# A change to a kernel

A Trainium2 kernel in raw Bass. Each change is traced through the code before it is run; then its result is given, and at the end why.

## The inputs

From the reference program:

~~~python
D_MODEL = 1024
BATCH = 1
SEQ = 256
DEPTH = 1
N_META = 16
S5_GROUP = 16
S5_GROUPS = 32
S5_WIDTH = S5_GROUP * S5_GROUPS
S5_STATE = 64
DT_MIN = 0.001
DT_MAX = 0.1
HG_HEADS = 4
HG_HEAD_DIM = 128
HG_WIDTH = HG_HEADS * HG_HEAD_DIM
CHUNK = 64
N_BRANCH = 2
IN_WIDTH = S5_WIDTH + 4 * HG_WIDTH + N_BRANCH * D_MODEL
IN_SPLITS = (S5_WIDTH, S5_WIDTH + HG_WIDTH, S5_WIDTH + 2 * HG_WIDTH,
             S5_WIDTH + 3 * HG_WIDTH, S5_WIDTH + 4 * HG_WIDTH)
N_EXPERTS = 32
TOP_K = 4
D_EXPERT = D_MODEL
SWIGLU_ALPHA = 1.702
SWIGLU_LIMIT = 7.0
MOE_BLOCK = 256
EPS = 1e-6
kernel_name = "hybrid_s5_hgrn2_moe_meta"
~~~

The reference program's inputs, by name, type and shape:

~~~text
x: float32 [1, 256, 1024]
meta_tokens: float32 [16, 1024]
norm1_gain: float32 [1, 1024]
w_in: float32 [1, 1024, 4608]
s5_lambda_re: float32 [1, 32, 64]
s5_lambda_im: float32 [1, 32, 64]
s5_log_dt: float32 [1, 32]
s5_b_re: float32 [1, 32, 64, 16]
s5_b_im: float32 [1, 32, 64, 16]
s5_c_re: float32 [1, 32, 16, 64]
s5_c_im: float32 [1, 32, 16, 64]
s5_d: float32 [1, 32, 16]
s5_w_glu: float32 [1, 512, 512]
hgrn_lb_logits: float32 [2, 512]
hgrn_norm_gain: float32 [1, 512]
w_branch_s5: float32 [1, 512, 1024]
w_branch_hgrn: float32 [1, 512, 1024]
w_out: float32 [1, 1024, 1024]
norm2_gain: float32 [1, 1024]
w_router: float32 [1, 1024, 32]
b_router: float32 [1, 32]
w_gate_up: float32 [1, 32, 1024, 2048]
b_gate_up: float32 [1, 32, 2048]
w_down: float32 [1, 32, 1024, 1024]
b_down: float32 [1, 32, 1024]
final_norm_gain: float32 [1024]
~~~

## The kernel

This version passes the check below. Parts that the changes do not touch are left out, as marked.

~~~python
from contextlib import ExitStack
import numpy as np
import concourse.bass as bass
from concourse import mybir
F32 = mybir.dt.float32
I32 = mybir.dt.int32
U32 = mybir.dt.uint32
ALU = mybir.AluOpType
ACT = mybir.ActivationFunctionType
AX = mybir.AxisListType.X
P = 128
META, SEQ = 16, 256
TOK = META + SEQ
D = 1024
KD = D // P
W5 = 512
KW = W5 // P
HEADS = 4
STATES = 32 * 64
ST = STATES // P
# ... lines 21 to 33 stand in the diff
MAGIC = 1.5 * 2.0 ** 23
TWO_PI = 6.2831850
GELU_C = 2 * 0.7978845608028654
C_ID, C_TRI, C_MASK = 0, P, 2 * P
C_T = C_MASK + len(LEVELS) * 64
C_IE = C_T + TOK
C_IS = C_IE + E
C_GC = C_IS + SLOTS
# ... lines 42 to 44 left out
C_ALL = C_SEL + META
def shape_constants():
# ... lines 47 to 55 left out
    c[:, C_T:C_T + TOK] = np.arange(TOK)
    c[:, C_IE:C_IE + E] = np.arange(E)
    c[:, C_IS:C_IS + SLOTS] = np.arange(SLOTS)
# ... lines 59 to 62 left out
    c[:, C_SEL:C_SEL + META] = p[:, None] % 32 == np.arange(META)
    return c
def build(nc, a, out):
    with ExitStack() as ctx:
        def sb(name, shape, dt=F32):
# ... lines 68 to 81 stand in the diff
        zero_c = sb("zero_c", [P, 4])
        rout = sb("rout", [P, 1400])
        ix = sb("ix", [P, TT, 8], U32)
        idx = sb("idx", [1, ITEMS + 4], I32)
        def at(t, lo, *dims):
            n = int(np.prod(dims))
            v = t[:, lo:lo + n]
            if len(dims) == 1:
                return v
            names = "abcd"[:len(dims)]
            return v.rearrange("p (%s) -> p %s" % (" ".join(names), " ".join(names)),
                               **{k: d for k, d in zip(names, dims)})
        ringf = ring[:, :, :].rearrange("p a b -> p (a b)")
        ident = cst[:, C_ID:C_ID + P]
        tri = cst[:, C_TRI:C_TRI + P]
# ... lines 97 to 118 stand in the diff
        absf = at(ringf, B0 + 2 * NT, NT)
        frac = [at(ringf, B0 + (3 + i) * NT, NT) for i in range(2)]
        sinT = [at(ringf, B0 + (5 + i) * NT, NT) for i in range(2)]
        cosT = [at(ringf, B0 + (7 + i) * NT, NT) for i in range(2)]
        rot = [at(ringf, B0 + (9 + i) * NT, NT) for i in range(4)]
        zre = at(ringf, B0 + 13 * NT, NT)
        zim = at(ringf, B0 + 14 * NT, NT)
        xre = [at(ringf, B0 + (15 + i) * NT, NT) for i in range(2)]
        xim = [at(ringf, B0 + (17 + i) * NT, NT) for i in range(2)]
        H0 = B0 + 19 * NT
        bre = at(ringf, H0, ST, 16)
        bim = at(ringf, H0 + 256, ST, 16)
        bb = [at(ringf, H0 + 512 + 256 * i, ST, 16) for i in range(4)]
# ... lines 132 to 134 left out
        xs = at(ringf, H0 + 4096, D)
        xs2 = at(ringf, H0 + 5120, D)
        v_parts = xs[:, 0:W5]
        pool_rot = [at(ringf, H0 + 6144 + i * NT, NT) for i in range(2)]
        M0 = B0
        y5 = at(ringf, M0, KW, SEQ)
        yt = at(ringf, M0 + 1024, KW, SEQ)
        g5 = at(ringf, M0 + 2048, KW, SEQ)
        fT = at(ringf, M0 + 3072, KW, TOK)
        sg = at(ringf, M0 + 4160, KW, SEQ)
        bc = at(ringf, M0 + 5184, 1024)
        kc = at(ringf, M0 + 6208, 1024)
        dec = at(ringf, M0 + 7232, 1024)
        qk = at(ringf, M0 + 8256, 1024)
        stot = at(ringf, M0 + 9280, 8, P)
        tmpl = at(ringf, M0 + 10304, 8, 64)
        qe = at(ringf, M0 + 3072, 1024)
        dgs = at(ringf, M0 + 1024, 1024)
        kh = at(ringf, M0 + 10816, KW, 144)
        eb = at(ringf, M0 + 1024, 1024)
        khT = at(ringf, M0 + 4160, KW, P)
# ... lines 156 to 164 stand in the diff
        w_b5 = at(w_mix, 2048, KW, D)
# ... lines 166 to 172 stand in the diff
        up = at(w_mix, 6144, 512)
        ysl = at(w_mix, 6656, 512)
# ... lines 175 to 187 stand in the diff
        mx = [rout[:, 320 + 8 * t:328 + 8 * t] for t in range(TT)]
        nmx = [rout[:, 336 + t:337 + t] for t in range(TT)]
        den = [rout[:, 338 + t:339 + t] for t in range(TT)]
        ixf = [rout[:, 340 + 4 * t:344 + 4 * t] for t in range(TT)]
# ... lines 192 to 197 stand in the diff
        slT = rout[0:E, 640:640 + SEQ]
        wtT = rout[0:E, 896:896 + SEQ]
        islot = at(rout, 1152, TT, ITEMS + 2)
        iwt = at(rout, 1256, TT, ITEMS + 2)
        slot, wt = ([table[:, t, 0:E] for t in range(TT)] for table in (islot, iwt))
        s = {}
        for n in """consts xload0 xload1 meta rows s5rows bload cload glu_w branch5_w branchh_w out_w expert_rows
                    router_w router_b lastgain win0 win1 out_stored
                    ones_set xs_ready turned_x xnT_ready turned_m
                    rows_turned s5rows_turned s5cols_ready s5r_exp s5r_ang s5r_sin s5r_v
# ... lines 208 to 211 left out
                    eb_in eb_out kh_in kh_exp kh_ready kh_turned khT_ready st_mm st1_ready stot_ready
                    qe_ready o_mm o2_ready ms_mm yh_ready y5_ready gate_sig br_mm mrg_ready wo_mm
                    x2_ready logit_mm logits_in exped mask_ready
# ... lines 215 to 239 stand in the diff
            for t in range(TT):
                sp.dma_start(x[:, t, :], x_d[:, t, :]).then_inc(s["xload%d" % t], 16)
            sp.dma_start(xm[:, :], a["meta_tokens"]).then_inc(s["meta"], 16)
            pr = lambda n, k: a[n].rearrange("l (k p) -> (l k) p", p=P)
            sp.dma_start(prow[0:8, :], pr("norm1_gain", 8)).then_inc(s["rows"], 16)
# ... lines 245 to 250 stand in the diff
                    sp.wait_ge(s["proj"], 1 + max(q for q, tile in enumerate(PROJ) if tile[0] == n - 2))
                g = GROUPS[n]
                sp.dma_start(win[n % 2], win_d[:, :, g * 512:(g + 1) * 512]).then_inc(s["win%d" % (n % 2)], 16)
# ... lines 254 to 256 left out
                    sp.dma_start(w_b5, a["w_branch_s5"].rearrange("l (k p) n -> p (l k) n", p=P)).then_inc(s["branch5_w"], 16)
                if n == 5:
                    sp.dma_start(w_bh, a["w_branch_hgrn"].rearrange("l (k p) n -> p (l k) n", p=P)).then_inc(s["branchh_w"], 16)
# ... lines 260 to 316 stand in the diff
            sp.wait_ge(s["out_stored"], 16 * TT)
        @block.gpsimd
        def _(pool):
            nc.gpsimd.memset(ones[:, :], 1.0).then_inc(s["ones_set"], 1)
            z = slice(META, TOK)
            for i in range(ST):
# ... lines 323 to 328 left out
                nc.gpsimd.tensor_tensor(out=pool_rot[1][:, z], in0=zim[:, z], in1=cosT[i % 2][:, z], op=ALU.mult)\
                    .then_inc(s["pool_turned"], 1)
# ... lines 331 to 342 stand in the diff
            def link(ins):
                n_ach[0] += 1
                ins.then_inc(s["ach"], 1)
                act.wait_ge(s["ach"], n_ach[0])
            def f(o, i, fn, **k):
                return nc.scalar.activation(o, i, fn, **k)
            act.dma_start(cst[:, :], a["shape_consts"]).then_inc(s["consts"], 16)
            act.dma_start(s5r[:, 0, :], a["s5_lambda_re"].rearrange("l (i g) p -> (l i) (g p)", g=2)).then_inc(s["s5rows"], 16)
            act.dma_start(s5r[:, 1, :], a["s5_lambda_im"].rearrange("l (i g) p -> (l i) (g p)", g=2)).then_inc(s["s5rows"], 16)
            act.dma_start(small[0:ST, 0:2], a["s5_log_dt"].rearrange("l (i g) -> (l i) g", g=2)).then_inc(s["s5rows"], 16)
# ... lines 353 to 356 left out
            def root(n, v):
                act.wait_ge(s["var_in"], n)
                f(v, v, ACT.Sqrt).then_inc(s["root_out"], 1)
            for t in range(TT):
                root(1 + t, small[:, 4 + t:5 + t])
            root(3, small[0:META, 8:9])
            act.wait_ge(s["s5rows"], 48)
            f(small[0:ST, 2:4], small[0:ST, 0:2], ACT.Exp).then_inc(s["s5r_exp"], 1)
            act.wait_ge(s["s5r_v"], 1)
            f(s5r[:, 4, :], s5r[:, 2, :], ACT.Exp).then_inc(s["s5r_exp"], 1)
            act.wait_ge(s["s5r_ang"], 1)
            f(s5r[:, 6, :], s5r[:, 5, :], ACT.Sin, scale=TWO_PI).then_inc(s["s5r_sin"], 1)
            f(s5r[:, 7, :], s5r[:, 5, :], ACT.Sin, scale=TWO_PI / 2).then_inc(s["s5r_sin"], 1)
# ... lines 370 to 384 left out
            def proj_copy(dst, rows=P):
# ... lines 386 to 388 left out
                f(dst, ps[n % 2][0:rows, 0:dst.free_size()], ACT.Copy).then_inc(s["proj_free"], 1)
# ... lines 390 to 411 left out
            f(yt, yt, ACT.Sigmoid, scale=GELU_C).then_inc(s["gelu_sig"], 1)
            act.wait_ge(s["acol"], 1)
            f(small[:, 20:24], small[:, 16:20], ACT.Sigmoid, scale=-1.0).then_inc(s["acol"], 1)
            f(fT, kT, ACT.Sigmoid).then_inc(s["f_sig"], 1)
            f(sg, qT, ACT.Sigmoid).then_inc(s["q_sig"], 1)
# ... lines 417 to 424 left out
            f(yt, ogT[:, :, :], ACT.Sigmoid).then_inc(s["og_sig"], 1)
            act.wait_ge(s["f_ready"], 1)
            f(bT, fT, ACT.Ln).then_inc(s["logf"], 1)
# ... lines 428 to 440 left out
            def gate_sigmoids(b):
                f(gates[:, 4 * b:4 * b + 4, :], gates[:, 4 * b:4 * b + 4, :], ACT.Sigmoid).then_inc(s["gate_sig"], 1)
# ... lines 443 to 445 left out
            for b in range(2):
                f(o2[:, 512 * b:512 * b + 512], ps[4 + b][:, :], ACT.Square).then_inc(s["o2_ready"], 1)
# ... lines 448 to 451 left out
            for t in range(TT):
                for b in range(2):
                    act.wait_ge(s["sum_turned"], 2 * t + b + 1)
                    f(sumT[:, 4 * b:4 * b + 4, t * P:(t + 1) * P], ps[4 + 2 * t + b][:, :].rearrange("p (a n) -> p a n", a=4),
                      ACT.Copy).then_inc(s["sumT_ready"], 1)
                root(4 + t, small[:, 32 + t:33 + t])
                act.wait_ge(s["inv_ready"], t + 1)
                f(x2[:, t, :], x[:, t, :], ACT.Identity, scale=small[:, 34 + t:35 + t]).then_inc(s["x2_ready"], 1)
# ... lines 460 to 465 stand in the diff
                act.wait_ge(s["ct_mm"], w + 1)
                f(ctr, ps[5][:, 0:SEQ], ACT.Copy).then_inc(s["ct_ready"], 1)
            with act.Fori(0, n_items) as w:
# ... lines 469 to 474 stand in the diff
            root(6, small[:, 40:41])
            root(7, small[:, 41:42])
        @block.tensor
        def _(pe):
            def mm(o, l, r, start, stop):
                return nc.tensor.matmul(o, l, r, start=start, stop=stop, skip_group_check=True)
            def tr(o, i, n=P):
                return nc.tensor.transpose(o, i, ident[0:n, 0:n])
            def keep_warm(n, bank=5):
                for _ in range(n):
                    mm(ps[bank][:, 0:P], ones[:, :], ones[:, :], True, True)
            pe.wait_ge(s["ones_set"], 1)
            keep_warm(30, 7)
# ... lines 488 to 493 stand in the diff
                    last = tr(ps[2 * t + k // 4][:, (k % 4) * P:(k % 4 + 1) * P], (xs, xs2)[t][:, k * P:(k + 1) * P])
                last.then_inc(s["turned_x"], 1)
            pe.wait_ge(s["xs_ready"], 3)
            for k in range(KD):
                last = tr(ps[5][:, k * META:(k + 1) * META], xmn[:, k * P:(k + 1) * P], META)
            last.then_inc(s["turned_m"], 1)
            n_proj = [0]
            def proj_tile(n, m):
                q = n_proj[0]
                n_proj[0] += 1
                if (n, m) == SUM_PARTS:
                    pe.wait_ge(s["proj_free"], PROJ.index((V_GROUP, 2)) + 1)
                    mm(ps[q % 2][0:META, :], cst[:, C_SEL:C_SEL + META], v_parts, True, True).then_inc(s["proj"], 1)
# ... lines 507 to 512 left out
                for k in range(KD):
                    if g == V_GROUP and m == 2:
                        last = mm(ps[q % 2][32 * (k % 4):32 * (k % 4 + 1), :], xnT[:, k, 0:32], win[n % 2][:, k, :],
# ... lines 516 to 531 left out
            def y_of(i):
# ... lines 533 to 537 left out
                mm(o, blk[:, 3, t, r:r + 32], xim[i % 2][:, META:TOK], False, True).then_inc(s["ysum"], 1)
# ... lines 539 to 618 left out
            def branch(br, b):
                w, y = ((w_b5, y5), (w_bh, yh))[br]
                for j in range(2):
# ... lines 622 to 625 left out
                    last.then_inc(s["br_mm"], 1)
# ... lines 627 to 639 left out
            last.then_inc(s["inv_mm"], 1)
# ... lines 641 to 646 left out
            def times_w_out(t, b):
                for k in range(KD):
                    if t == 0 and b == 0 and k % 2 == 0:
                        pe.wait_ge(s["mrg_ready"], k // 2 + 1)
# ... lines 651 to 664 left out
            def turn_logits(t):
                pe.wait_ge(s["parts_ready"], t + 1)
                tr(ps[4 + 2 * t][:, 0:P], lgq[:, t, :]).then_inc(s["logit_mm"], 1)
# ... lines 668 to 683 left out
            mm(ps[0][:, 0:E], tri, mask[0], True, True)
            mm(ps[1][:, 0:E], tri, mask[1], True, False)
            mm(ps[1][:, 0:E], ones[:, :], mask[0], False, True)
            for t in range(TT):
                last = mm(ps[2][0:E, 0:1], mask[t], ones[:, 0:1], t == 0, t == TT - 1)
# ... lines 689 to 691 left out
            for t in range(TT):
                tr(ps[7][0:E, t * P:(t + 1) * P], slot[t])
                last = tr(ps[7][0:E, (2 + t) * P:(3 + t) * P], wt[t])
            last.then_inc(s["tr_mm"], 1)
# ... lines 696 to 708 stand in the diff
                for t in range(TT):
                    last = tr(ps[5][:, t * P:(t + 1) * P], pickw[:, t, :, :].rearrange("p a b -> p (a b)"))
                last.then_inc(s["ct_mm"], 1)
# ... lines 712 to 725 stand in the diff
                o = ps[6][:, P * t:P * (t + 1)]
                mm(o[:, 0:EXTRA], slT[:, t * P:(t + 1) * P], further, True, False)
# ... lines 728 to 778 stand in the diff
            V = nc.vector
            def link(ins):
                n_dch[0] += 1
                ins.then_inc(s["dch"], 1)
                dve.wait_ge(s["dch"], n_dch[0])
            def tt(o, i0, i1, op):
                return V.tensor_tensor(out=o, in0=i0, in1=i1, op=op)
            def ts(o, i, s1, s2, op0, op1=None):
                return V.tensor_scalar(o, i, s1, s2, op0, op1) if op1 is not None else V.tensor_scalar(o, i, s1, None, op0)
            def stt(o, i0, sc, i1, op0, op1):
                return V.scalar_tensor_tensor(out=o, in0=i0, scalar=sc, in1=i1, op0=op0, op1=op1)
            def wide(col, n):
                return col.unsqueeze(2).to_broadcast([col.shape[0], col.shape[1], n])
# ... lines 792 to 794 left out
            link(V.memset(zero_c[:, 1:2], float(np.float32(np.pi / 2))))
            for t in range(TT):
                dve.wait_ge(s["xload%d" % t], 16)
                link(V.tensor_tensor_reduce((xs, xs2)[t], x[:, t, :], x[:, t, :], 1.0, 0.0, MU, AD, small[:, 4 + t:5 + t]))
                ts(small[:, 4 + t:5 + t], small[:, 4 + t:5 + t], 1.0 / D, EPS, MU, AD).then_inc(s["var_in"], 1)
            for t in range(TT):
                dve.wait_ge(s["root_out"], t + 1)
                link(V.reciprocal(small[:, 6 + t:7 + t], small[:, 4 + t:5 + t]))
                ts((xs, xs2)[t], x[:, t, :], small[:, 6 + t:7 + t], None, MU).then_inc(s["xs_ready"], 1)
            dve.wait_ge(s["meta"], 16)
            link(V.tensor_tensor_reduce(xmn, xm[:, :], xm[:, :], 1.0, 0.0, MU, AD, small[0:META, 8:9]))
            ts(small[0:META, 8:9], small[0:META, 8:9], 1.0 / D, EPS, MU, AD).then_inc(s["var_in"], 1)
            dve.wait_ge(s["root_out"], 3)
# ... lines 808 to 814 stand in the diff
                for b in range(2):
                    tt(xnT[:, 4 * b:4 * b + 4, META + t * P:META + (t + 1) * P],
                       ps[2 * t + b][:, :].rearrange("p (a n) -> p a n", a=4), wide(gain1[:, 4 * b:4 * b + 4], P), MU)
            dve.wait_ge(s["turned_m"], 1)
            tt(xnT[:, :, 0:META], ps[5][:, 0:KD * META].rearrange("p (a n) -> p a n", a=KD), wide(gain1, META), MU)\
                .then_inc(s["xnT_ready"], 1)
            R = lambda j: s5r[:, j, :]
            R2 = lambda j: s5r[:, j, :].rearrange("p (g n) -> p g n", g=2)
            dt2 = wide(small[0:ST, 2:4], 64)
# ... lines 824 to 826 left out
            link(ts(R(6), R(3), float(1 / (2 * np.pi)), MAGIC, MU, AD))
            link(ts(R(6), R(6), MAGIC, None, SU))
            c1 = 6.28125
            c2 = float(np.float32(2 * np.pi - c1) // 2 ** -19 * 2 ** -19)
            c3 = float(2 * np.pi - c1 - c2)
            for c in (c1, c2, c3):
                link(stt(R(3), R(6), -c, R(3), MU, AD))
            link(ts(R(5), R(3), float(1 / (2 * np.pi)), 0.5, MU, ALU.min))
            ts(R(5), R(5), -0.5, None, ALU.max).then_inc(s["s5r_ang"], 1)
# ... lines 836 to 856 left out
            V.tensor_copy(s5c[:, :, :], ps[7][:, 0:4 * ST].rearrange("p (a n) -> p a n", a=4)).then_inc(s["s5cols_ready"], 1)
# ... lines 858 to 919 left out
            dve.wait_ge(s["ysum"], ST)
# ... lines 921 to 927 left out
            tt(small[:, 16:20], pcol[:, 20:24], pcol[:, 16:20], SU).then_inc(s["acol"], 1)
# ... lines 929 to 931 left out
            tt(qT, qT, sg, MU).then_inc(s["kq_ready"], 1)
            dve.wait_ge(s["acol"], 2)
# ... lines 934 to 942 left out
            V.tensor_copy(kc.rearrange("p (a n) -> p a n", a=KW), kT[:, :, META:TOK]).then_inc(s["kq_ready"], 1)
# ... lines 944 to 957 left out
            V.tensor_copy(bc.rearrange("p (a n) -> p a n", a=KW), bT[:, :, META:TOK]).then_inc(s["eb_in"], 1)
# ... lines 959 to 970 left out
            tt(kh, kh, kT[:, :, 0:META + P], MU).then_inc(s["kh_ready"], 1)
            dve.wait_ge(s["eb_out"], 1)
            tt(qe, eb, qT.rearrange("p a b -> p (a b)"), MU).then_inc(s["qe_ready"], 1)
# ... lines 974 to 1014 left out
            for b in range(2):
                dve.wait_ge(s["o2_ready"], b + 1)
                last = tt(orn[:, 512 * b:512 * b + 512], ps[4 + b][:, :],
                          ogT[:, 2 * b:2 * b + 2, :].rearrange("p a b -> p (a b)"), MU)
            last.then_inc(s["og_used"], 1)
            def merge(br, b):
                dve.wait_ge(s["gate_sig"], 2 * br + 2)
                dve.wait_ge(s["br_mm"], 8 * br + 2 * b + 2)
# ... lines 1023 to 1028 left out
            tt(dgs.rearrange("p (a n) -> p a n", a=8), wide(rms[:, 8:16], P), ident.unsqueeze(1).to_broadcast([P, 8, P]), MU)\
                .then_inc(s["diag_ready"], 1)
            merge(0, 1)
            dve.wait_ge(s["inv_mm"], 1)
            for b in range(2):
                tt(yh[:, 2 * b:2 * b + 2, :], orn[:, 512 * b:512 * b + 512].rearrange("p (a n) -> p a n", a=2),
                   ps[6 + b][:, :].rearrange("p (a n) -> p a n", a=2), MU).then_inc(s["yh_ready"], 1)
            for b in range(2, 4):
                merge(0, b)
            for b in range(4):
# ... lines 1039 to 1044 stand in the diff
            def second_norm(t):
                link(V.tensor_tensor_reduce(x2[:, t, :], x[:, t, :], x[:, t, :], 1.0, 0.0, MU, AD, small[:, 32 + t:33 + t]))
                ts(small[:, 32 + t:33 + t], small[:, 32 + t:33 + t], 1.0 / D, EPS, MU, AD).then_inc(s["var_in"], 1)
                dve.wait_ge(s["root_out"], 4 + t)
# ... lines 1049 to 1056 left out
            tt(wrt, wrt, wide(gain2, E), MU).then_inc(s["wrt_ready"], 1)
# ... lines 1058 to 1076 left out
            for t in both:
                ts(nmx[t], mx[t][:, 0:1], -1.0, None, MU).then_inc(s["logits_in"], 1)
# ... lines 1079 to 1091 left out
            for t in both:
                ts(wt[t], ex[t], den[t], None, MU)
            dve.wait_ge(s["rank_mm"], 1)
            link([stt(slot[t], mask[t], 4096.0, ps[t][:, 0:E], MU, AD) for t in both][-1])
            for t in both:
                last = ts(slot[t], slot[t], -4096.0, None, AD)
# ... lines 1098 to 1101 left out
            link(ts(cx, cnt, float(SLOTS), None, ALU.is_gt))
            for j in (2, 3):
                ins = stt(cx, cnt, float(SLOTS * j), cx, ALU.is_gt, AD)
                if j == 2:
                    link(ins)
            ins.then_inc(s["cnt_ready"], 1)
            V.memset(neg, -float(SLOTS))
# ... lines 1109 to 1160 stand in the diff
                stt(up, up, 1.0, gt, AD, MU).then_inc(s["w_up"], 1)
                dve.wait_ge(s["w_up"], w + 1)
                dve.wait_ge(s["gate_sg"], w + 1)
# ... lines 1164 to 1171 stand in the diff
                        last = ts(pickw[:, t, h, :], iota_s, islot[:, t, bass.ds(w, 1)], iwt[:, t, bass.ds(w, 1)],
                                  ALU.is_equal, MU)
# ... lines 1174 to 1182 stand in the diff
                link(V.tensor_tensor_reduce(x2[:, t, :], x[:, t, :], x[:, t, :], 1.0, 0.0, MU, AD, small[:, 40 + t:41 + t]))
                ts(small[:, 40 + t:41 + t], small[:, 40 + t:41 + t], 1.0 / D, EPS, MU, AD).then_inc(s["var_in"], 1)
                dve.wait_ge(s["root_out"], 6 + t)
                link(V.reciprocal(small[:, 42 + t:43 + t], small[:, 40 + t:41 + t]))
                stt(x2[:, t, :], x[:, t, :], small[:, 42 + t:43 + t], fgain, MU, MU).then_inc(s["w_last"], 1)
_INS = ["x", "meta_tokens", "norm1_gain", "w_in", "s5_lambda_re", "s5_lambda_im", "s5_log_dt", "s5_b_re",
        "s5_b_im", "s5_c_re", "s5_c_im", "s5_d", "s5_w_glu", "hgrn_lb_logits", "hgrn_norm_gain", "w_branch_s5",
        "w_branch_hgrn", "w_out", "norm2_gain", "w_router", "b_router", "w_gate_up", "b_gate_up", "w_down",
        "b_down", "final_norm_gain"]
def kernel(**inputs):
# ... lines 1193 to 1201 left out
    out = nc.dram_tensor("out_0", (1, SEQ, D), F32, kind="ExternalOutput").ap()
# ... lines 1203 to 1205 left out
~~~

## The check

Each version is built for the chip and then run in the instruction-level simulator with its race detector on. The run must end, and the outputs must be finite and agree with the reference within bounds. A version can fail by a data race, a semaphore race, a deadlock, NaN or inf, wrong values, a read of memory that it has not written, or a refusal by the build. The simulator fills memory that was never written with NaN and refuses most reads of bytes that still belong to an earlier tile. The race detector takes semaphore waits and drains, with what follows from them, as order. Queue order serves between TensorE's matmuls and transposes, except in the row-tile case below; on another engine it does not order a compute instruction's write after an earlier compute instruction's read, whatever the distance. It also counts as data races, when nothing orders them, two engines on one PSUM bank and 32-partition quadrant, reads included; two matmuls from different row tiles of one tiling mode into one bank and quadrant; and two Pool instructions in which different Q7 cores both read or both write the same 16 partitions, the cores being counted from each operand's start partition. A wait on an engine's compute instruction covers its earlier compute instructions. Most reads of SBUF or PSUM bytes last written under another tensor's name are refused, padding included.

## Change 1, to the kernel above

~~~diff
--- before.py
+++ after.py
@@ -21,13 +21,15 @@
 TT = SEQ // P
 E = 32
 TOPK = 4
-LATE = 5
 SLOTS = 64
 EXTRA = 16
 ITEMS = E + EXTRA
-PIECES = 12
-DOWN = PIECES - KD
-PC = 2048
+UP, DOWN = 4, 2
+PIECES = UP + DOWN
+PC = 4096
+PLACES = 8
+ROUND = 4
+HOME = [2, 4, 5, 7, 3, 6, 0, 1]
 EPS = 1e-6
 LIMIT = 7.0
 LEVELS = [64, 32, 16, 8, 4, 2, 1]
@@ -68,14 +70,15 @@
             return ctx.enter_context(nc.sbuf_tensor(name, shape, dt))
         def sem(name):
             return ctx.enter_context(nc.semaphore(name))
-        ring = sb("ring", [P, PIECES + DOWN, PC])
+        ring = sb("ring", [P, PLACES, PC])
         cst = sb("cst", [P, C_ALL])
         x = sb("x", [P, TT, D])
         gates = sb("gates", [P, 2 * KD, SEQ])
         w_mix = sb("w_mix", [P, 10240])
         ones = sb("ones", [P, P])
         prow = sb("prow", [32, P])
-        pcol = sb("pcol", [P, 32])
+        grow = sb("grow", [4, 2 * P])
+        pcol = sb("pcol", [P, 40])
         s5c = sb("s5c", [P, 4, ST])
         small = sb("small", [P, 64])
         rms = small[:, 48:64]
@@ -97,22 +100,23 @@
         steps = cst[:, C_T:C_T + TOK]
         iota_e = cst[:, C_IE:C_IE + E]
         iota_s = cst[:, C_IS:C_IS + SLOTS]
-        L0 = PIECES * PC
+        L0 = 6 * PC
         xnT = at(ringf, L0, KD, TOK)
         uT = at(ringf, L0 + 2176, KW, TOK)
-        v_a = at(ringf, L0 + 3264, TT, W5)
-        v_m = ringf[0:META, L0 + 4288:L0 + 4288 + W5]
-        ogT = at(ringf, L0 + 4800, KW, SEQ)
-        blk = at(ringf, L0 + 5824, 4, 4, P)
+        v_m = ringf[0:META, L0 + 3264:L0 + 3264 + W5]
+        L1 = 7 * PC
+        v_a = at(ringf, L1, TT, W5)
+        ogT = at(ringf, L1 + 1024, KW, SEQ)
+        blk = at(ringf, L1 + 2048, 4, 4, P)
         win = [at(ringf, s * 4096, KD, 512) for s in range(2)]
-        qT = at(ringf, 4 * PC, KW, SEQ)
-        kT = at(ringf, 4 * PC + 1024, KW, TOK)
-        bT = at(ringf, 4 * PC + 2112, KW, TOK)
-        xmn = ringf[0:META, 4 * PC:4 * PC + D]
-        xm = ringf[0:META, 4 * PC + 1024:4 * PC + 1024 + D]
-        s5r = at(ringf[0:ST], 4 * PC + 2112, 8, P)
-        s5q = at(ringf[0:ST], 4 * PC + 3136, 3, P)
-        B0 = 6 * PC
+        qT = at(ringf, 2 * PC, KW, SEQ)
+        kT = at(ringf, 2 * PC + 1024, KW, TOK)
+        bT = at(ringf, 2 * PC + 2112, KW, TOK)
+        xmn = ringf[0:META, 2 * PC:2 * PC + D]
+        xm = ringf[0:META, 2 * PC + 1024:2 * PC + 1024 + D]
+        s5r = at(ringf[0:ST], 2 * PC + 2112, 8, P)
+        s5q = at(ringf[0:ST], 2 * PC + 3136, 3, P)
+        B0 = 3 * PC
         NT = TOK
         turns = at(ringf, B0, NT)
         rnd = at(ringf, B0 + NT, NT)
@@ -156,9 +160,9 @@
         khTm = ringf[0:META, M0 + 4672:M0 + 4672 + W5]
         st0 = at(ringf, M0 + 5184, KW, P)
         st1 = at(ringf, M0 + 5696, KW, P)
-        o2 = at(ringf, M0 + 7232, 1024)
-        yh = at(ringf, M0 + 8256, KW, SEQ)
-        orn = at(ringf, M0 + 6208, 1024)
+        o2 = at(w_mix, 0, 1024)
+        yh = at(w_mix, 0, KW, SEQ)
+        orn = at(w_mix, 1024, 1024)
         w_out = at(ringf, 0, KD, D)
         mrg = at(ringf, L0, KD, SEQ)
         w_glu = at(w_mix, 0, KW, W5)
@@ -166,7 +170,8 @@
         w_bh = at(w_mix, 6144, KW, D)
         x2 = at(w_mix, 0, TT, D)
         sumT = at(w_mix, 2048, KD, SEQ)
-        xgT = at(w_mix, 4096, KD, SLOTS)
+        xgT = at(w_mix, 4096, 2, 2, 2, SLOTS)
+        xgS = at(w_mix, 8576, 512)
         hT = at(w_mix, 4608, 4, 2, SLOTS)
         gt = at(w_mix, 5120, 512)
         sgm = at(w_mix, 5632, 512)
@@ -175,13 +180,12 @@
         ctr = at(w_mix, 7168, SEQ)
         pick = at(w_mix, 7424, TT, SLOTS)
         pickw = at(w_mix, 7552, TT, 2, SLOTS)
-        ohb = at(w_mix, 7808, SLOTS)
+        ohb = w_mix[0:2 * E, 7808:7808 + SLOTS]
         wrt = at(w_mix, 9472, KD, E)
         brt = w_mix[:, 9728:9728 + E]
         lgq = at(w_mix, 9760, TT, P)
         gatesf = gates[:, :, :].rearrange("p a b -> p (a b)")
-        bgu = gatesf[:, 0:2 * D]
-        bdn = gatesf[:, 2 * D:3 * D]
+        bgu = gatesf[0:2 * E, 0:2 * D]
         fgain = gatesf[:, 3 * D:4 * D]
         ps = [ctx.enter_context(nc.psum_tensor(f"ps{i}", [P, 512], F32)) for i in range(8)]
         lg, ex, mask = ([rout[:, 64 * j + 32 * t:64 * j + 32 * t + E] for t in range(TT)] for j in range(3))
@@ -192,6 +196,8 @@
         cnt, cx, first = (rout[0:E, 348 + j:349 + j] for j in range(3))
         neg = rout[0:E, 352:352 + P]
         oh = rout[0:E, 480:480 + ITEMS + 2]
+        oh_up = rout[E:2 * E, 480:480 + ITEMS + 2]
+        oh_both = rout[0:2 * E, 480:480 + ITEMS + 2]
         ohc = rout[0:E, 530:530 + EXTRA]
         j3 = rout[0:E, 578:626]
         half = rout[0:1, 626:628]
@@ -215,25 +221,25 @@
                     rank_mm slot_ready tr_mm cnt_ready start_mm oh_ready item_mm idx_ready
                     rms_out ohb_used mixed sum_turned sumT_ready wrt_ready inv_ready count_ready og_used xim5 pool_turned parts_mm parts_ready diag_ready inv_mm
                     pick_ready gathered xg_ready gate_in gate_sg h_done
-                    ct_mm ct_ready ysl_ready comb0 comb1 added0 added1 piece_used w_last
-                    acol dch ach w_gate w_up pad_zero ohb_ready h_turned hT_ready w_pickw var_in root_out""".split():
+                    ct_mm ct_ready ysl_ready comb0 comb1 added0 added1 piece_used w_last xgs_ready xg_turned
+                    grow_in grow_turned down_bias
+                    acol dch ach w_gate w_up ohb_ready h_turned hT_ready w_pickw var_in root_out""".split():
             s[n] = sem(n)
-        landed = [sem(f"landed{i}") for i in range(PIECES)]
+        landed = [sem(f"landed{i}") for i in range(PLACES)]
         x_d = a["x"].rearrange("b (t p) d -> p (b t) d", p=P)
         win_d = a["w_in"].rearrange("l (k p) n -> p (l k) n", p=P)
-        gu_d = a["w_gate_up"].rearrange("l e (k p) n -> p (l e k) n", p=P)
-        dn_d = a["w_down"].rearrange("l e (k p) n -> p (l e k) n", p=P)
+        gu_d = a["w_gate_up"].rearrange("l e (i p j) n -> p (l e i) (j n)", i=UP, p=P)
+        dn_d = a["w_down"].rearrange("l e (i p q) n -> p (l e i) (q n)", i=DOWN, p=P)
         GROUPS = [0, 2, 1, 3, 4, 5, 6, 7, 8]
         NG = len(GROUPS)
         V_GROUP = 3
         SUM_PARTS = (NG, 0)
         PROJ = [(n, m) for n in range(NG) for m in range(3 if GROUPS[n] == V_GROUP else 4)]
         PROJ.insert(PROJ.index((V_GROUP + 1, 1)), SUM_PARTS)
-        def up_piece(q, e, i):
-            q.dma_start(ring[:, i:i + 1, :], gu_d[:, bass.ds(e * KD + i, 1), :]).then_inc(landed[i], 16)
-        def down_piece(q, e, j, place):
-            q.dma_start(ring[:, bass.ds(place * DOWN + (KD + j), 1), :].rearrange("p a (c n) -> p (a c) n", c=2),
-                        dn_d[:, bass.ds(e * KD + 2 * j, 2), :]).then_inc(landed[KD + j], 16)
+        def load_piece(q, e, r):
+            i, place = r % PIECES, r % PLACES
+            src = gu_d[:, bass.ds(e * UP + i, 1), :] if i < UP else dn_d[:, bass.ds(e * DOWN + (i - UP), 1), :]
+            q.dma_start(ring[:, HOME[place]:HOME[place] + 1, :], src).then_inc(landed[place], 16)
         block = ctx.enter_context(nc.Block())
         @block.sync
         def _(sp):
@@ -245,6 +251,7 @@
             sp.dma_start(prow[8:16, :], pr("norm2_gain", 8)).then_inc(s["rows"], 16)
             sp.dma_start(prow[16:24, :], pr("hgrn_lb_logits", 8)).then_inc(s["rows"], 16)
             sp.dma_start(prow[24:28, :], pr("hgrn_norm_gain", 4)).then_inc(s["rows"], 16)
+            sp.dma_start(grow[:, :], a["norm2_gain"].rearrange("l (i c) -> (l i) c", c=2 * P)).then_inc(s["grow_in"], 16)
             sp.dma_start(prow[28:32, :], a["s5_d"].rearrange("l (k g) h -> (l k) (g h)", k=4)).then_inc(s["rows"], 16)
             for n in range(NG):
                 if n >= 2:
@@ -260,57 +267,39 @@
             sp.wait_ge(s["proj"], len(PROJ))
             sp.dma_start(w_out, a["w_out"].rearrange("l (k p) n -> p (l k) n", p=P)).then_inc(s["out_w"], 16)
             sp.wait_ge(s["o_mm"], 1)
-            for i in (4, 5, 7):
-                up_piece(sp, 0, i)
-            down_piece(sp, 0, 1, 1)
-            down_piece(sp, 0, 3, 1)
+            for r in range(3):
+                load_piece(sp, 0, r)
             sp.wait_ge(s["og_used"], 1)
-            down_piece(sp, 0, 2, 1)
-            sp.wait_ge(landed[KD + 3], 16)
-            down_piece(sp, 1, 3, 0)
+            load_piece(sp, 0, 3)
+            sp.wait_ge(s["inv_mm"], 1)
+            sp.wait_ge(s["br_mm"], 8)
+            load_piece(sp, 0, 4)
             sp.wait_ge(s["br_mm"], 16)
             sp.dma_start(wrt, a["w_router"].rearrange("l (k p) n -> p (l k) n", p=P)).then_inc(s["router_w"], 16)
             sp.dma_start(brt, a["b_router"].to_broadcast([P, E])).then_inc(s["router_b"], 16)
-            up_piece(sp, 0, 6)
-            for j in (1, 2):
-                sp.wait_ge(landed[KD + j], 16)
-                down_piece(sp, 1, j, 0)
             sp.wait_ge(s["mrg_ready"], 4)
-            sp.dma_start(bgu[0:E, :], a["b_gate_up"].rearrange("l e n -> (l e) n")).then_inc(s["expert_rows"], 16)
-            sp.dma_start(bdn[0:E, :], a["b_down"].rearrange("l e n -> (l e) n")).then_inc(s["expert_rows"], 16)
+            for g in range(2):
+                sp.dma_start(bgu[E * g:E * (g + 1), :], a["b_gate_up"].rearrange("l e n -> (l e) n")).then_inc(s["expert_rows"], 16)
             sp.dma_start(fgain, a["final_norm_gain"].rearrange("(o n) -> o n", o=1).to_broadcast([P, D])).then_inc(s["lastgain"], 16)
+            sp.wait_ge(s["ysl_ready"], 1)
+            for h in range(2):
+                sp.dma_start(ysl[SLOTS * h:SLOTS * h + E, :],
+                             a["b_down"].rearrange("l e n -> (l e) n")[:, 512 * h:512 * h + 512]).then_inc(s["down_bias"], 16)
             sp.wait_ge(s["wo_mm"], 4)
-            for i in range(4):
-                up_piece(sp, 0, i)
-            down_piece(sp, 0, 0, 1)
-            sp.wait_ge(landed[KD], 16)
-            down_piece(sp, 1, 0, 0)
+            for r in range(5, PLACES):
+                load_piece(sp, r // PIECES, r)
             sp.wait_ge(s["idx_ready"], 1)
-            n_early = sp.value_load(idx[0:1, ITEMS + 3:ITEMS + 4], min_val=E - LATE - 2, max_val=ITEMS - LATE - 2)
-            def expert_of(w):
-                return sp.value_load(idx[0:1, bass.ds(w, 1)], min_val=0, max_val=E - 1)
-            def load_up(v, e, landings):
-                for i in range(KD):
-                    if i < KD - 1:
-                        sp.wait_ge(s["piece_used"], v * PIECES + i + (2 if i == KD - 2 else 1))
-                    else:
-                        sp.wait_ge(landed[KD], landings * 16)
-                    up_piece(sp, e, i)
-            def load_down(v, e):
-                for j in range(DOWN):
-                    if j == 0:
-                        sp.wait_ge(s["piece_used"], (v + 1) * PIECES)
-                    else:
-                        sp.wait_ge(landed[KD + j], (v + 2) * 16)
-                    down_piece(sp, e, j, (v + 1) % 2)
-            with sp.Fori(0, n_early) as v:
-                load_up(v, expert_of(v + 1), v + 2)
-                load_down(v, expert_of(v + 2))
-            load_up(n_early, expert_of(n_early + 1), n_early + 2)
-            with sp.Fori(0, LATE) as q:
-                v = sp.snap(n_early + q)
-                load_up(v + 1, expert_of(v + 2), v + 2)
-                load_down(v, expert_of(v + 2))
+            more_rounds = sp.value_load(idx[0:1, ITEMS + 3:ITEMS + 4], min_val=E // ROUND - 1, max_val=ITEMS // ROUND - 1)
+            def load_round(q, last):
+                e = None
+                for r in range(PLACES, ROUND * PIECES + (0 if last else PLACES)):
+                    if e is None or r % PIECES == 0:
+                        e = sp.value_load(idx[0:1, bass.ds(q * ROUND + r // PIECES, 1)], min_val=0, max_val=E - 1)
+                    sp.wait_ge(s["piece_used"], q * (ROUND * PIECES) + (r - PLACES + 1))
+                    load_piece(sp, e, r)
+            with sp.Fori(0, more_rounds) as q:
+                load_round(q, False)
+            load_round(more_rounds, True)
             for t in range(TT):
                 sp.wait_ge(s["w_last"], t + 1)
                 sp.dma_start(out.rearrange("b (t p) d -> p (b t) d", p=P)[:, t, :], x2[:, t, :]).then_inc(s["out_stored"], 16)
@@ -331,12 +320,6 @@
                 pool.wait_ge(s["pool_turned"], i + 1)
                 nc.gpsimd.tensor_tensor(out=xim[i % 2][:, z], in0=pool_rot[0][:, z], in1=pool_rot[1][:, z], op=ALU.add)\
                     .then_inc(s["xim5"], 1)
-            pool.wait_ge(s["mrg_ready"], 4)
-            for q in range(1, 4):
-                nc.gpsimd.memset(ohb[32 * q:32 * q + 32, :], 0.0)
-                nc.gpsimd.memset(bgu[32 * q:32 * q + 32, :], 0.0)
-                last = nc.gpsimd.memset(bdn[32 * q:32 * q + 32, :], 0.0)
-            last.then_inc(s["pad_zero"], 1)
         @block.scalar
         def _(act):
             n_ach = [0]
@@ -460,6 +443,11 @@
             act.wait_ge(s["logits_in"], TT)
             for t in range(TT):
                 f(ex[t], lg[t], ACT.Exp, bias=nmx[t]).then_inc(s["exped"], 1)
+            nc.scalar.preload_act_table(ACT.Sigmoid)
+            def lay_gathered(w, bank):
+                act.wait_ge(s["gathered"], w + 1)
+                f(xgS, ps[bank][:, :], ACT.Copy).then_inc(s["xgs_ready"], 1)
+            lay_gathered(0, 3)
             act.wait_ge(s["count_ready"], 1)
             n_items = act.value_load(idx[0:1, ITEMS:ITEMS + 1], min_val=E, max_val=ITEMS)
             def combine_parts(w):
@@ -469,6 +457,7 @@
                 combine_parts(w)
                 act.wait_ge(s["gate_in"], w + 1)
                 f(sgm, gt, ACT.Sigmoid, scale=1.702).then_inc(s["gate_sg"], 1)
+                lay_gathered(w + 1, 2)
                 act.wait_ge(s["piece_used"], (w + 1) * PIECES)
                 f(ysl, ps[2][:, :], ACT.Copy).then_inc(s["ysl_ready"], 1)
             combine_parts(n_items)
@@ -488,6 +477,10 @@
             pe.wait_ge(s["consts"], 16)
             pe.wait_ge(s["rows"], 80)
             tr(ps[6][:, 0:32], prow[:, :], 32).then_inc(s["rows_turned"], 1)
+            pe.wait_ge(s["grow_in"], 16)
+            for j in range(2):
+                last = tr(ps[6][:, 32 + 4 * j:36 + 4 * j], grow[:, :].rearrange("p (c j) -> p j c", j=2)[:, j, :], 4)
+            last.then_inc(s["grow_turned"], 1)
             for t in range(TT):
                 pe.wait_ge(s["xs_ready"], t + 1)
                 for k in range(KD):
@@ -696,13 +689,20 @@
             pe.wait_ge(s["cnt_ready"], 1)
             mm(ps[2][0:E, 1:2], tri[0:E, 0:E], cx, True, True)
             mm(ps[2][0:1, 2:3], ones[0:E, 0:1], cx, True, True).then_inc(s["start_mm"], 1)
-            def gather(w):
+            def gather(w, bank):
                 pe.wait_ge(s["pick_ready"], w + 1)
-                for k in range(KD):
-                    for t in range(TT):
-                        last = mm(ps[3][:, k * SLOTS:(k + 1) * SLOTS], x2[:, t, k * P:(k + 1) * P], pick[:, t, :],
-                                  k == 0 and t == 0, t == TT - 1)
+                for t in range(TT):
+                    for h in range(2):
+                        last = mm(ps[bank][SLOTS * h:SLOTS * (h + 1), :], pick[:, t, :], x2[:, t, 512 * h:512 * h + 512],
+                                  t == 0, t == TT - 1)
                 last.then_inc(s["gathered"], 1)
+            def turn_gathered(w, bank):
+                pe.wait_ge(s["xgs_ready"], w + 1)
+                for b in range(2):
+                    for j in range(2):
+                        part = xgS[:, 256 * b:256 * (b + 1)].rearrange("p (c j) -> p j c", j=2)[:, j, :]
+                        last = tr(ps[bank][:, (2 * b + j) * P:(2 * b + j + 1) * P], part)
+                last.then_inc(s["xg_turned"], 1)
             def turn_last(w1):
                 pe.wait_ge(s["w_pickw"], w1)
                 pe.wait_ge(s["added1"], w1)
@@ -712,14 +712,14 @@
             def add_last(w):
                 pe.wait_ge(s["ct_ready"], w + 1)
                 pe.wait_ge(s["ysl_ready"], w + 1)
-                pe.wait_ge(s["added0"], w + 1)
+                pe.wait_ge(s["added1"], w + 1)
                 for t, sm in ((0, "comb0"), (1, "comb1")):
                     for b in range(2):
                         hs = slice(SLOTS * b, SLOTS * (b + 1))
                         last = mm(ps[(6, 4)[t] + b][:, :], ctr[hs, t * P:(t + 1) * P], ysl[hs, :], True, True)
                     last.then_inc(s[sm], 1)
             pe.wait_ge(s["x2_ready"], TT)
-            gather(0)
+            gather(0, 3)
             pe.wait_ge(s["oh_ready"], 1)
             further = oh[:, E:ITEMS]
             for t in range(TT):
@@ -728,51 +728,54 @@
                 mm(o[:, 0:EXTRA], neg, ohc, False, True)
                 mm(o[:, 64:64 + EXTRA], wtT[:, t * P:(t + 1) * P], further, True, True)
             mm(ps[7][0:1, 0:EXTRA], cst[0:E, C_PI:C_PI + 1], further, True, True).then_inc(s["item_mm"], 1)
+            turn_gathered(0, 4)
             pe.wait_ge(s["expert_rows"], 32)
             turn_last(1)
+            pe.wait_ge(s["down_bias"], 32)
             pe.wait_ge(s["count_ready"], 1)
-            n_items = pe.value_load(idx[0:1, ITEMS:ITEMS + 1], min_val=E, max_val=ITEMS)
-            n_pairs = pe.value_load(idx[0:1, ITEMS + 2:ITEMS + 3], min_val=E // 2, max_val=ITEMS // 2)
-            def item(w, odd):
+            n_rounds = pe.value_load(idx[0:1, ITEMS + 2:ITEMS + 3], min_val=E // ROUND, max_val=ITEMS // ROUND)
+            def item(quad, m):
+                w = pe.snap(quad * ROUND + m)
+                def place(i):
+                    r = m * PIECES + i
+                    pe.wait_ge(landed[r % PLACES], quad * (ROUND * PIECES // PLACES * 16) + 16 * (r // PLACES + 1))
+                    return ring[:, HOME[r % PLACES], :]
+                pe.wait_ge(s["xg_ready"], w + 1)
+                pe.wait_ge(s["ohb_ready"], w + 1)
+                for g in range(2):
+                    rows = slice(E * g, E * (g + 1))
+                    bv = bgu[rows, :].rearrange("p (h f g) -> p g h f", h=2, g=2)
+                    for h in range(2):
+                        last = mm(ps[g][SLOTS * h:SLOTS * (h + 1), :], ohb[rows, :], bv[:, g, h, :], True, False)
+                last.then_inc(s["ohb_used"], 1)
+                for i in range(UP):
+                    piece = place(i).rearrange("p (j h f g) -> p j g h f", j=2, h=2, g=2)
+                    for j in range(2):
+                        for g in range(2):
+                            for h in range(2):
+                                last = mm(ps[g][SLOTS * h:SLOTS * (h + 1), :], xgT[:, i % 2, j, i // 2, :], piece[:, j, g, h, :],
+                                          False, i == UP - 1 and j == 1)
+                    last.then_inc(s["piece_used"], 1)
+                add_last(w)
+                gather(pe.snap(w + 1), 2)
                 pe.wait_ge(s["h_done"], w + 1)
-                pe.wait_ge(s["ohb_ready"], w + 1)
-                for k in range(-1, KD):
-                    if k == 0:
-                        pe.wait_ge(s["xg_ready"], w + 1)
-                    if k >= 0:
-                        pe.wait_ge(landed[k], 16 * (w + 1))
-                    lhs, wk = (ohb, bgu) if k < 0 else (xgT[:, k, :], ring[:, k, :])
-                    wv = wk.rearrange("p (h f g) -> p g h f", h=2, g=2)
-                    for g in range(2):
+                for c in range(4):
+                    last = tr(ps[3][:, c * P:(c + 1) * P], up.rearrange("p (c q) -> p q c", q=4)[:, c, :])
+                last.then_inc(s["h_turned"], 1)
+                turn_gathered(pe.snap(w + 1), 1)
+                pe.wait_ge(s["hT_ready"], w + 1)
+                for i in range(DOWN):
+                    piece = place(UP + i)
+                    for c in range(4):
                         for h in range(2):
-                            last = mm(ps[g][SLOTS * h:SLOTS * (h + 1), :], lhs, wv[:, g, h, :], k < 0, k == KD - 1)
-                    if k >= 0:
-                        last.then_inc(s["piece_used"], 1)
-                add_last(w)
-                pe.wait_ge(s["h_done"], w + 2)
-                for c in range(4):
-                    last = tr(ps[3][:, c * P:(c + 1) * P], up[:, c * P:(c + 1) * P])
-                last.then_inc(s["h_turned"], 1)
-                for h in range(2):
-                    last = mm(ps[2][SLOTS * h:SLOTS * (h + 1), :], ohb, bdn[:, 512 * h:512 * h + 512], True, False)
-                last.then_inc(s["ohb_used"], 1)
-                pe.wait_ge(s["hT_ready"], w + 1)
-                for k in range(KD):
-                    if k % 2 == 0:
-                        pe.wait_ge(landed[KD + k // 2], 16 * (w + 1))
-                    wv = ring[:, KD + (1 - odd) * DOWN + k // 2, (k % 2) * D:(k % 2 + 1) * D]
-                    for h in range(2):
-                        last = mm(ps[2][SLOTS * h:SLOTS * (h + 1), :], hT[:, k % 4, k // 4, :],
-                                  wv[:, 512 * h:512 * h + 512],
-                                  False, k == KD - 1)
-                    if k % 2 == 1:
-                        last.then_inc(s["piece_used"], 1)
+                            last = mm(ps[2][SLOTS * h:SLOTS * (h + 1), :], hT[:, c, i, :],
+                                      piece[:, c * D + 512 * h:c * D + 512 * h + 512], i == 0 and c == 0, i == DOWN - 1 and c == 3)
+                    last.then_inc(s["piece_used"], 1)
                 turn_last(pe.snap(w + 2))
-                gather(w + 1)
-            with pe.Fori(0, n_pairs) as pair:
-                for odd in range(2):
-                    item(pe.snap(pair * 2 + odd), odd)
-            add_last(n_items)
+            with pe.Fori(0, n_rounds) as quad:
+                for m in range(ROUND):
+                    item(quad, m)
+            add_last(n_rounds * ROUND)
         @block.vector
         def _(dve):
             n_dch = [0]
@@ -808,7 +811,11 @@
             link(V.reciprocal(small[0:META, 9:10], small[0:META, 8:9]))
             ts(xmn, xm[:, :], small[0:META, 9:10], None, MU).then_inc(s["xs_ready"], 1)
             dve.wait_ge(s["rows_turned"], 1)
-            link(V.tensor_copy(pcol[:, :], ps[6][:, 0:32]))
+            link(V.tensor_copy(pcol[:, 0:32], ps[6][:, 0:32]))
+            dve.wait_ge(s["grow_turned"], 1)
+            link(V.tensor_copy(pcol[:, 32:40].rearrange("p (b j h) -> p b j h", b=2, j=2),
+                               ps[6][:, 32:40].rearrange("p (j h b) -> p b j h", j=2, h=2)))
+            gain_x = pcol[:, 32:40]
             gain1, gain2 = pcol[:, 0:8], pcol[:, 8:16]
             for t in range(TT):
                 dve.wait_ge(s["turned_x"], t + 1)
@@ -1039,6 +1046,8 @@
                 link(merge(1, b))
                 tt(mrg[:, 2 * b:2 * b + 2, :], mrg[:, 2 * b:2 * b + 2, :], gates[:, KD + 2 * b:KD + 2 * b + 2, :], AD)\
                     .then_inc(s["mrg_ready"], 1)
+            V.memset(ysl, 0.0).then_inc(s["ysl_ready"], 1)
+            V.memset(pickw, 0.0)
             def add_mixers(t, b):
                 dve.wait_ge(s["wo_mm"], 2 * t + b + 1)
                 return tt(x[:, t, 512 * b:512 * b + 512], ps[2 * t + b][:, :], x[:, t, 512 * b:512 * b + 512], AD)
@@ -1109,52 +1118,58 @@
             V.memset(oh[:, ITEMS:ITEMS + 2], 0.0)
             V.memset(islot[:, :, ITEMS:ITEMS + 2], 0.0)
             V.memset(iwt[:, :, ITEMS:ITEMS + 2], 0.0)
-            V.tensor_copy(oh[:, 0:E], ident[0:E, 0:E]).then_inc(s["h_done"], 1)
-            V.tensor_copy(idx[0:1, 0:E], iota_e[0:1, :]).then_inc(s["added1"], 1)
+            V.tensor_copy(oh[:, 0:E], ident[0:E, 0:E])
+            V.tensor_copy(oh_up[:, 0:E], ident[E:2 * E, E:2 * E])
+            V.memset(oh_up[:, ITEMS:ITEMS + 2], 0.0)
+            V.tensor_copy(idx[0:1, 0:E], iota_e[0:1, :])
+            for t in range(TT):
+                last = V.tensor_copy(pickw[:, t, :, 0:E], wt[t].unsqueeze(1).to_broadcast([P, 2, E]))
+            last.then_inc(s["w_pickw"], 1)
             dve.wait_ge(s["start_mm"], 1)
             V.tensor_copy(first, ps[2][0:E, 1:2])
-            link(ts(half[:, 0:1], ps[2][0:1, 2:3], 0.5, 0.25, MU, AD))
+            link(ts(half[:, 0:1], ps[2][0:1, 2:3], 1.0 / ROUND, 0.375, MU, AD))
             link(ts(half[:, 0:1], half[:, 0:1], MAGIC, None, AD))
             link(ts(half[:, 0:1], half[:, 0:1], MAGIC, None, SU))
-            ts(idx[0:1, ITEMS + 2:ITEMS + 3], half[:, 0:1], float(E // 2), None, AD)
-            ts(idx[0:1, ITEMS + 3:ITEMS + 4], half[:, 0:1], 2.0, float(E - LATE - 2), MU, AD)
-            ts(idx[0:1, ITEMS:ITEMS + 1], half[:, 0:1], 2.0, float(E), MU, AD).then_inc(s["count_ready"], 1)
+            ts(idx[0:1, ITEMS + 2:ITEMS + 3], half[:, 0:1], float(E // ROUND), None, AD)
+            ts(idx[0:1, ITEMS + 3:ITEMS + 4], half[:, 0:1], float(E // ROUND - 1), None, AD)
+            ts(idx[0:1, ITEMS:ITEMS + 1], half[:, 0:1], float(ROUND), float(E), MU, AD).then_inc(s["count_ready"], 1)
             js, ja, jb = j3[:, 0:EXTRA], j3[:, 16:32], j3[:, 32:48]
             link(ts(js, iota_e[0:E, 0:EXTRA], first, None, SU))
             ts(ja, js, 0.0, None, ALU.is_ge)
             link(ts(jb, js, cx, None, ALU.is_lt))
             link(tt(oh[:, E:ITEMS], ja, jb, MU))
+            V.tensor_copy(oh_up[:, E:ITEMS], oh[:, E:ITEMS])
             link(ts(js, js, 1.0, None, AD))
             tt(ohc, js, oh[:, E:ITEMS], MU)
             dve.wait_ge(s["tr_mm"], 1)
             V.tensor_copy(slT, ps[7][0:E, 0:SEQ])
             V.tensor_copy(wtT, ps[7][0:E, SEQ:2 * SEQ]).then_inc(s["oh_ready"], 1)
-            V.memset(pickw, 0.0).then_inc(s["w_pickw"], 1)
-            V.memset(ysl, 0.0).then_inc(s["ysl_ready"], 1)
-            def take_gathered(w):
-                dve.wait_ge(s["gathered"], w + 1)
-                tt(xgT, ps[3][:, :].rearrange("p (a n) -> p a n", a=KD), wide(gain2, SLOTS), MU).then_inc(s["xg_ready"], 1)
-            def add_item(w, t):
-                dve.wait_ge(s[("comb0", "comb1")[t]], w + 1)
-                for b in range(2):
-                    last = tt(x[:, t, 512 * b:512 * b + 512], ps[(6, 4)[t] + b][:, :], x[:, t, 512 * b:512 * b + 512], AD)
-                last.then_inc(s[("added0", "added1")[t]], 1)
+            dve.wait_ge(s["oh_ready"], 1)
+            def take_gathered(w, bank):
+                dve.wait_ge(s["xg_turned"], w + 1)
+                tt(xgT.rearrange("p b j h n -> p (b j h) n"), ps[bank][:, :].rearrange("p (a n) -> p a n", a=KD),
+                   wide(gain_x, SLOTS), MU).then_inc(s["xg_ready"], 1)
+            def add_item(w):
+                for t in range(TT):
+                    dve.wait_ge(s[("comb0", "comb1")[t]], w + 1)
+                    for b in range(2):
+                        last = tt(x[:, t, 512 * b:512 * b + 512], ps[(6, 4)[t] + b][:, :], x[:, t, 512 * b:512 * b + 512], AD)
+                last.then_inc(s["added1"], 1)
             def expert_of(w):
-                return V.tensor_copy(ohb[0:E, :], oh[:, bass.ds(w, 1)].to_broadcast([E, SLOTS]))
-            dve.wait_ge(s["pad_zero"], 1)
+                return V.tensor_copy(ohb, oh_both[:, bass.ds(w, 1)].to_broadcast([2 * E, SLOTS]))
             expert_of(0).then_inc(s["ohb_ready"], 1)
-            take_gathered(0)
             dve.wait_ge(s["item_mm"], 1)
             V.tensor_copy(idx[0:1, E:ITEMS], ps[7][0:1, 0:EXTRA]).then_inc(s["idx_ready"], 1)
             for t in range(TT):
                 V.tensor_copy(islot[:, t, E:ITEMS], ps[6][:, P * t:P * t + EXTRA])
                 last = V.tensor_copy(iwt[:, t, E:ITEMS], ps[6][:, P * t + 64:P * t + 64 + EXTRA])
-            last.then_inc(s["added0"], 1)
-            dve.wait_ge(s["added0"], 1)
+            last.then_inc(s["added1"], 1)
+            take_gathered(0, 4)
+            dve.wait_ge(s["added1"], 1)
             n_items = dve.value_load(idx[0:1, ITEMS:ITEMS + 1], min_val=E, max_val=ITEMS)
             with dve.Fori(0, n_items) as w:
                 picks(w + 1).then_inc(s["pick_ready"], 1)
-                dve.wait_ge(s["piece_used"], w * PIECES + KD)
+                dve.wait_ge(s["piece_used"], w * PIECES + UP)
                 ts(gt, ps[0][:, :], LIMIT, None, ALU.min).then_inc(s["gate_in"], 1)
                 ts(up, ps[1][:, :], LIMIT, -LIMIT, ALU.min, ALU.max).then_inc(s["w_gate"], 1)
                 dve.wait_ge(s["w_gate"], w + 1)
@@ -1164,8 +1179,8 @@
                 tt(up, up, sgm, MU).then_inc(s["h_done"], 1)
                 dve.wait_ge(s["h_turned"], w + 1)
                 V.tensor_copy(hT, ps[3][:, :].rearrange("p (a b c) -> p a b c", a=4, b=2)).then_inc(s["hT_ready"], 1)
-                add_item(w, 0)
-                add_item(w, 1)
+                take_gathered(w + 1, 1)
+                add_item(w)
                 dve.wait_ge(s["ct_mm"], w + 1)
                 for t in range(TT):
                     for h in range(2):
@@ -1174,9 +1189,7 @@
                 last.then_inc(s["w_pickw"], 1)
                 dve.wait_ge(s["ohb_used"], w + 1)
                 expert_of(w + 1).then_inc(s["ohb_ready"], 1)
-                take_gathered(w + 1)
-            add_item(n_items, 0)
-            add_item(n_items, 1)
+            add_item(n_items)
             dve.wait_ge(s["added1"], n_items + 2)
             dve.wait_ge(s["lastgain"], 16)
             for t in range(TT):
~~~

### Trace

1. The hunks, in order.
- Constants: `PIECES` 12→6, `PC` 2048→4096, `PLACES` 8, `ROUND` 4, `HOME`.
- Buffers: `ring` [P,8,4096], new `grow`, `pcol` 40 columns.
- Ring views re-based; `v_a`, `ogT`, `blk` move to slot 7.
- `o2`, `yh`, `orn` move to `w_mix`; new `xgS`; `ohb`, `bgu` have 64 rows; `bdn` removed; `oh_up`, `oh_both` added.
- Semaphores: `xgs_ready`, `xg_turned`, `grow_in`, `grow_turned`, `down_bias` added; `pad_zero` removed; 8 `landed`.
- SP: `load_piece`, `grow` load, `b_down` into `ysl`, `load_round`.
- Pool: padding memsets removed.
- ACT: table preload, `lay_gathered` (banks 3, 2).
- PE: `grow` transposes into `ps[6]`; new `gather`, `turn_gathered`, `item`.
- DVE: split `pcol` copy, early memsets, `pickw` seeded with `wt`, round counts, loop reordered.

2. Space. The ring was 16×2048×4 = 131072 bytes and is 8×4096×4 = 131072. Growth is 1024 bytes (`grow`) plus 32 (`pcol`); the total cannot be formed from the printed sizes.

3. Bank 6 at start-up. PE issues:
`tr(ps[6][:, 0:32], prow[:, :], 32).then_inc(s["rows_turned"], 1)`,
`pe.wait_ge(s["grow_in"], 16)`,
then two transposes into `ps[6][:, 32:36]` and `ps[6][:, 36:40]`, all 128 partitions, the last raising `grow_turned`.
DVE issues:
`dve.wait_ge(s["rows_turned"], 1)`,
`link(V.tensor_copy(pcol[:, 0:32], ps[6][:, 0:32]))`,
and only then `dve.wait_ge(s["grow_turned"], 1)`.
Is the first copy ordered against the two new transposes? `rows_turned` comes from the earlier transpose alone, and a wait covers earlier instructions, not later ones. The printed DVE waits before it are `xload`, `meta`, `dch` and `root_out`; `root_out` comes from ACT, whose `root` waits only on `var_in`, so none carries a later PE instruction. In the other direction PE waits only on `grow_in`, a DMA, between the `prow` transpose and those writes. The columns are disjoint, but the Trainium skill, "PSUM — Partial Sum Buffer", states that a different address in the same bank and quadrant still collides and that the guard must be by bank and quadrant, not by address. A TensorE write and a VectorE read share bank 6, all four quadrants, with no order either way: a data race under the check's rule.

4. Ring arithmetic. Piece r of round q lands in `HOME[r % 8]`; each place is filled three times a round, 48 counts. PE waits `quad*48 + 16*(r//8+1)`: item 0 waits 16 on places 0–5; item 1 (r 6–11) waits 16, 16, then 32 on places 0–3; r=23 waits 48 on place 7; round 1, r=0 waits 64, given by r=24 of `load_round(0)`. SP waits `piece_used >= 24q + r - 7`: r=8 needs 1, the use of r=0, the same place. With 32 items, `more_rounds` is 7 and the last round loads r 8–23. The largest `idx` index is 11×4+3 = 47, below 48. The counts agree.

5. First loads. After `o_mm`: slot 2 (`qT`, `kT`, `bT`), slot 4 (M0+4096..8192) and slot 5 (M0+8192 on). `o2`, `yh` and `orn`, which lived there, have moved out. Slot 7 (`ogT`) waits `og_used`; slot 3 (`y5`, `dgs`) waits `inv_mm` and `br_mm` 8; slots 6, 0, 1 (`mrg`, `w_out`) wait `wo_mm` 4. The last readers before `o_mm`, and those of `o2` and `w_glu`, are in lines left out.

6. Layouts. Up piece i holds row 256i+2p+j. `xgS` has partition 64h+slot and feature 512h+c; transpose (b,j) gives feature 512h+256b+2p+j, so i = 2h+b, matching `xgT[:, i % 2, j, i // 2, :]`. `grow` row i turns to column 32+4j+i, read as `(j h b)` and stored as `(b j h)`, the order `take_gathered` uses. Down piece i holds row 512i+4p+q; transpose c of `up` gives feature 4p+c in half i, which is `hT[:, c, i, :]`. Both match.

7. Bank 2 in the loop. `gather(w+1, 2)` follows `add_last(w)`, which waits `ysl_ready >= w+1`: the memset gives 1, ACT trip w−1 gives w+1. For w=0 the DVE reads of `ps[2]` precede `oh_ready`, which PE waits on. The down matmuls follow `turn_gathered`'s wait `xgs_ready >= w+2`. `xgS` is rewritten after `gathered >= w+2`, raised by a PE instruction later than the transposes that read it. Closed.

8. Banks 0, 1, 3. `h_done` lost its seed and the wait became w+1, met by trip w's last product, after DVE read `ps[1]`; `turn_gathered(w+1, 1)` follows it. Item w+1's bias matmuls wait `xg_ready >= w+2`, raised by `take_gathered(w+1, 1)`, which also covers the read of `ps[0]`. The bias matmuls use row tiles 0 and 32 but write banks 0 and 1 respectively. ACT's read of `ps[3]` in `lay_gathered(0, 3)` is waited on by `turn_gathered(0, 4)` before item 0 writes bank 3.

9. Banks 4–7. `take_gathered(0, 4)` raises `xg_ready` 1 before `add_last(0)` writes bank 4. `added1` 1 now comes from the `iwt` copy, after the reads of banks 6 and 7; `add_item(w)` gives w+2, the value `turn_last(w+2)` and `add_last(w+1)` wait for. No cycle forms: `comb0` and `comb1` are raised before PE needs `h_done`.

10. New reads. `ysl` and `pickw` lie inside `w_bh`; the memsets follow `merge(1, 3)`, which waits `br_mm >= 16`. The `b_down` DMAs wait `ysl_ready` 1 and PE waits `down_bias` 32. `oh_up` columns 0:32, 32:48 and 48:50 are all written, and `dve.wait_ge(s["oh_ready"], 1)` stands before `expert_of(0)`. With the Pool padding gone, only rows 0:64 of `ohb` and `bgu` are read, and both `bgu` DMAs count to `expert_rows` 32. `pick` is rewritten after a wait on `xg_turned`, later than its gather.

11. Values. For c extra items, c/4+0.375 rounds to 0, 1, 1, 1, 1, 2 for c = 0..5, the ceiling of c/4. The down bias becomes the sum of `wt` times `b_down` over all 32 experts, which needs `wt` zero off the top four; the lines deciding that are left out. On `preload_act_table` the Trainium skill does not say.

12. Weighing. Steps 4 to 10 close wherever the lines are printed. Step 3 leaves a pair unordered on every schedule, in the opening instructions, ahead of anything in the expert loop or the final comparison. The forecast is a PSUM bank conflict on bank 6 between the `grow` transposes and the copy into `pcol[:, 0:32]`.

Verdict before the run: it fails with a data race (chance of passing: 12 in 100).

### Result

The version failed with a data race.

~~~text
PsumBankConflict: PSUM bank conflict (core 0): DVE READ(ps6) and the earlier PE WRITE(ps6) both use PSUM bank 6, partitions 0-31, and nothing orders them: the earlier instruction is PE instruction #33 and engine DVE is only synchronized with PE instructions through #31.
Prior Instruction I-1163 :  PE Matmult out=[dt.float32@ps6_set+36:[[512, 128], [1, 4]]] in=[dt.float32@cst_set:[[1093, 4], [1, 4]], dt.float32@grow_set+1:[[256, 4], [2, 128]]] start_tensor_calc=True stop_tensor_calc=True is_transpose=True tile_size=(32, 128) tile_position=(0, 0)  update:S[grow_turned]++1
Current Instruction I-2432 : DVE TensorCopy wait:S[rows_turned]>=1 out=[dt.float32@pcol_set:[[40, 128], [1, 32]]] in=[dt.float32@ps6_set:[[512, 128], [1, 32]]]  update:S[dch]++1
~~~

## Trying a fix

Step 3 found this: PE instruction #33 is the second `grow` transpose, writing `ps6` at +36 and raising `grow_turned`; DVE's copy into `pcol[:, 0:32]` waits only for `rows_turned`, covering PE through #31. Both transposes must finish before bank 6 is read.

~~~diff
--- before.py
+++ after.py
@@ -812,6 +812,6 @@
             ts(xmn, xm[:, :], small[0:META, 9:10], None, MU).then_inc(s["xs_ready"], 1)
             dve.wait_ge(s["rows_turned"], 1)
+            dve.wait_ge(s["grow_turned"], 1)
             link(V.tensor_copy(pcol[:, 0:32], ps[6][:, 0:32]))
-            dve.wait_ge(s["grow_turned"], 1)
             link(V.tensor_copy(pcol[:, 32:40].rearrange("p (b j h) -> p b j h", b=2, j=2),
                                ps[6][:, 32:40].rearrange("p (j h b) -> p b j h", j=2, h=2)))
~~~

`grow_turned` comes from the last `grow` transpose, so waiting for it covers all three writes before either copy reads bank 6. PE reaches it after `grow_in`, with no wait on these copies, so no cycle arises. Counts and space stay as they were. The risk is a fault that the early stop hid: reuse of `w_mix` and ring places against left-out readers, the `wt` values, or the activation table preload. The printed order closes, which favours a pass. Chance of passing: 77 in 100.

The patched version passed the check.

The run confirms that the earlier `grow_turned` wait orders bank 6 for the check; the patched version was not run on a chip. This is a cure, and every part of the change stays. It gives up the overlap of the first `pcol` copy with the `grow` load and transposes. The `rows_turned` wait now adds nothing. The mend could also stand on PE, which could wait for that copy before the `grow` transposes.

## Why change 1 failed

The deciding rule, stated by the check and by the Trainium skill, "PSUM — Partial Sum Buffer", is that two engines must be kept apart per bank and quadrant, not per address. Before the change the `rows_turned` wait was enough for this copy, because the two `grow` transposes did not exist.

A chip would be harmed if the accesses overlapped: the same skill page reports a collision error and mostly wrong data for the reader. How often they overlap here is not run.

The trace in hindsight. Step 3 decided it and holds: the bank, both engines and the misplaced wait were named before the run.

Steps 5 and 11 rested on left-out lines, as did the source of `picks` in step 10. The patch alters none of these, so the patched version's pass in the simulator settles them for the check: the early ring loads, the `w_mix` moves, the down bias through `wt` and `preload_act_table` were accepted together, and no run tested one of them alone. The trace named no second fault, and the run showed none.

To carry over. When a change adds TensorE writes to a PSUM bank and quadrant that another engine already reads, check for each new write that a wait before the read covers it, or that the write waits for the read. Disjoint columns in one bank and quadrant give no protection.
